# Decoder layer: sparse attention, gated recurrence, cross attention, convolutional gated FFN

A Trainium2 kernel in Tile, and a series of changes to it. Each change is traced through the code, then its result is given.

Each weight strip of `specs` comes by a DMA from the sync queue into a `wraw` tile, is split by the scalar and vector engines into a high and a low F32R part, and is multiplied with the split input by three matmuls per block into a PSUM bank. `dense` does this for the two column ranges of `CUTS`; the vector engine moves each bank to SBUF, and that move and the follow-up work wait in `evacs` and `pending` until the next half's `between`. Attention, the gated recurrence and the later norms are Python generators in `sides`, and each `sides.pump()` advances every live generator by one step in list order, which fixes where their instructions stand in the code. Tile orders the engines by the reads and writes of each tile in that code order and gives slots by tag: 59 for tag `a`, and five `aux`, two `dense` and one `dec` bank in PSUM.

## The inputs

The reference program's inputs, by name, type and shape:

~~~text
x_prompt: float32 [1, 512, 1024]
x_sample: float32 [8, 4, 1024]
cache_win_k: float32 [1, 8, 2048, 8, 64]
cache_win_v: float32 [1, 8, 2048, 8, 64]
state_hgrn: float32 [1, 8, 4, 128, 128]
state_ffn_conv: float32 [1, 8, 2, 2816]
cache_mem_k: float32 [1, 8, 256, 4, 128]
cache_mem_v: float32 [1, 8, 256, 4, 128]
mem_prompt: float32 [1, 256, 1024]
hg_lb_logits: float32 [2, 512]
norm_mix: float32 [1, 1024]
w_in: float32 [1, 1024, 3584]
att_out_norm: float32 [1, 512]
hg_out_norm: float32 [1, 512]
w_out: float32 [1, 1024, 1024]
norm_cross: float32 [1, 1024]
norm_mem: float32 [1, 1024]
w_cq: float32 [1, 1024, 512]
w_ck: float32 [1, 1024, 512]
w_cv: float32 [1, 1024, 512]
w_co: float32 [1, 512, 1024]
norm_ffn: float32 [1, 1024]
w_gate: float32 [1, 1024, 2816]
w_up: float32 [1, 1024, 2816]
conv_w: float32 [1, 3, 2816]
conv_b: float32 [1, 2816]
w_down: float32 [1, 2816, 1024]
norm_final: float32 [1024]
~~~

## The kernel

This version passes the check below. Parts that the changes do not touch are left out, as marked.

~~~python
import math
from contextlib import ExitStack
import numpy as np
import concourse.bass as bass
import concourse.tile as tile
from concourse import mybir
from concourse._compat import with_exitstack
F32 = mybir.dt.float32
F32R = mybir.dt.float32r
AF = mybir.ActivationFunctionType
ALU = mybir.AluOpType
AX = mybir.AxisListType
D = 1024
SEQ = 512
NB = 8
TS = 4
NS = NB * TS
N = SEQ + NS
KT = D // 128
PAST = 2048
NMEM = 256
DFF = 2816
FT = DFF // 128
EPS = 1e-6
NH = 8
XH = 4
HGH = 4
NEG = -1.0e30
LN_SET = "natural_log_exp_and_others"
FFN_ORDER = (("up", 0, 7), ("down", 0, 6), ("up", 7, 13), ("down", 6, 12), ("up", 13, 22), ("down", 12, 18),
             ("down", 18, 22))
LEVELS = (1, 2, 4, 8, 16, 32, 64)
FW = 564
NA = 59
ROWS = [16 * i + j for i in range(96) for j in range(TS)] + list(range(1536, 2048))
NR = len(ROWS)
HALF = NR // 2
QUART = NR // 4
AHEAD = 5
CUTS = ((0, 256), (256, 288))
PACE = (1, 1, 2)
MIX_ORDER = (("h", 0), ("q", 0), ("q", 1), ("q", 2), ("q", 3), ("k", 0), ("k", 1), ("k", 2), ("k", 3), ("v", 0),
             ("h", 1), ("v", 1), ("h", 2), ("v", 2), ("h", 3), ("v", 3))
WO_ORDER = (4, 5, 6, 0, 1, 7, 2, 3)
HG_WAIT = (2, 0)
CO_EARLY = (2, 3)
WO_HALVES = 3
WO_EARLY = 7
NCK = NR // 128
VEC_COLS = {}
CST_COLS = {}
def _span(table, name, n):
    at = sum(b - a for a, b in table.values())
    table[name] = (at, at + n)
for _n, _c in (("norm_mix", KT), ("norm_cross", KT), ("norm_mem", KT), ("norm_ffn", KT), ("norm_final", KT),
               ("att_out_norm", 4), ("hg_out_norm", 4), ("lb0", 4), ("lb1", 4), ("conv_w0", FT), ("conv_w1", FT),
               ("conv_w2", FT), ("conv_b", FT)):
    _span(VEC_COLS, _n, _c)
for _n, _c in (("ident", 128), ("ones", 128), ("blk64", 128), ("dist", 512), ("lnc", 512), ("dbias", NR + 2 * NS),
               ("mask_a", 96), ("mask_b", 96), ("mask_s", 96), ("batch", NB), ("h8", 8), ("h4", 4), ("sel8", 16),
               ("sel4", 16), ("sel32", 32), ("own", 2)):
    _span(CST_COLS, _n, _c)
NVEC = max(b for _, b in VEC_COLS.values())
NCST = max(b for _, b in CST_COLS.values())
def _counts(d):
    d = np.asarray(d)
    return (((d >= 0) & (d <= 128)).astype(np.int64) + ((d >= 0) & (d <= 512) & (d % 4 == 0))
            + ((d >= 0) & (d <= 2048) & (d % 16 == 0)))
def _log_counts(d):
    c = _counts(d)
    return np.where(c > 0, np.log(np.maximum(c, 1)), NEG)
def _constants():
    c = np.zeros((128, NCST), np.float32)
    def put(name, a):
        lo, hi = CST_COLS[name]
        c[:a.shape[0], lo:hi] = a.reshape(a.shape[0], hi - lo)
# ... lines 77 to 98 left out
    def level(w):
        if w == 0:
            return s[:, None] == u[None, :]
        return ((s[:, None] // (2 * w) == u[None, :] // (2 * w)) & ((s[:, None] // w) % 2 == 0)
                & ((u[None, :] // w) % 2 == 1))
# ... lines 104 to 116 left out
    def __init__(self):
        self.live = []
    def add(self, gen):
        self.live.append(gen)
        return gen
    def pump(self):
        for g in list(self.live):
            if next(g, self) is self:
                self.live.remove(g)
    def drain(self, *gens):
        while any(g in self.live for g in gens):
            self.pump()
@with_exitstack
def tile_decoder_step(ctx: ExitStack, tc: tile.TileContext, xT, memT, kwT, vw, s0, conv_in, mkT, mv, vecs, cst,
# ... lines 131 to 133 left out
    one = ctx.enter_context(tc.tile_pool(name="one", bufs=1))
    act = ctx.enter_context(tc.tile_pool(name="act", bufs=1))
    wgt = ctx.enter_context(tc.tile_pool(name="wgt", bufs=1))
    strm_ctx = ExitStack()
    strm = strm_ctx.enter_context(tc.tile_pool(name="strm", bufs=1))
    psum = ctx.enter_context(tc.tile_pool(name="psum", bufs=1, space=bass.MemoryType.PSUM))
    ctx.enter_context(tc.manual_schedule())
    def A(name, shape=None, dt=F32):
        return act.tile(shape or [128, FW], dt, tag="a", name=name, bufs=NA)
    def R(name):
        return act.tile([128, FW], F32R, tag="a", name=name, bufs=NA)[:, :N]
    def small(name, n=1):
        return one.tile([128, n], F32, tag=f"small{n}", name=name, bufs=16)
    def PD(name):
        return psum.tile([128, 512], F32, tag="dense", name=name, bufs=2)
    def PX(name):
        return psum.tile([128, 512], F32, tag="aux", name=name, bufs=5)
    def PDEC(name):
        return psum.tile([128, 512], F32, tag="dec", name=name, bufs=1)
    sides = Sides()
    evacs, pending = [], []
    def release():
        while evacs:
            evacs.pop(0)()
    def flush():
        release()
        while pending:
            pending.pop(0)()
    def step():
        flush()
        sides.pump()
    def leave(dst, src, wait=4):
        def gen():
            for _ in range(wait):
                yield
            nc.sync.dma_start(dst, src)
        sides.add(gen())
    nc.scalar.preload_act_table_set(LN_SET)
    vec = one.tile([128, NVEC], F32, name="vec")
    cs = one.tile([128, NCST], F32, name="cs")
    eps = one.tile([128, 1], F32, name="eps")
    nc.gpsimd.memset(eps, EPS)
    def V(name, i=0):
        return vec[:, VEC_COLS[name][0] + i:VEC_COLS[name][0] + i + 1]
    def C(name):
        return cs[:, CST_COLS[name][0]:CST_COLS[name][1]]
    specs = []
    for what, i in MIX_ORDER:
        if (what, i) == ("h", 0):
            specs.append(w_in[20])
            continue
        specs += [w_in[c + i] for c in {"q": (0,), "k": (4,), "v": (8,), "h": (16, 12, 24, 20)}[what]]
    specs += [w_ck[i] for i in range(4)]
    specs += [w_cv[256 * i:256 * i + 256, :].rearrange("(k p) c -> p k c", p=128) for i in range(4)]
    resident = {*range(len(specs), len(specs) + WO_HALVES)}
    specs += [w_out[i] for i in range(8)]
    resident |= {*range(len(specs), len(specs) + 12)}
    specs += [w_cq[i] for i in range(4)] + [w_co[i] for i in range(8)]
    for what, k0, k1 in FFN_ORDER:
        if what == "up":
            for j in range(k0, k1):
                specs += [w_up[j], w_gate[j]]
        else:
            if k1 == FT:
                resident.update(range(len(specs), len(specs) + KT))
            specs += [w_down[m][:, 128 * k0:128 * k1] for m in range(KT)]
    class Weights:
        def __init__(self):
            self.raw, self.hl, self.whole, self.i = {}, {}, {}, 0
        def load(self, i):
            if i < len(specs) and i not in self.raw and (i < 3 or i - 3 in self.hl):
                src = specs[i]
                if len(src.shape) == 2:
                    src = src.rearrange("p (k c) -> p k c", c=128)
                k = src.shape[1] * src.shape[2] // 128
                t = wgt.tile([128, 8, 128], F32, tag="wraw", name=f"wr{i}", bufs=3)
                dst = t[:, :k, :]
                if src.shape[2] != 128:
                    dst = dst.rearrange("p k c -> p (k c)").rearrange("p (k c) -> p k c", c=src.shape[2])
                nc.sync.dma_start(dst, src)
                self.raw[i] = (t, k)
        def split(self, i):
            if i < len(specs) and i not in self.hl:
                raw, k = self.raw[i]
                self.hl[i] = []
                if i in resident:
                    tiles = [(A(f"wh{i}_{c}", [128, 4, 128], F32R), A(f"wl{i}_{c}", [128, 4, 128], F32R), c, c + 4)
                             for c in range(0, k, 4)]
                else:
                    tiles = [(wgt.tile([128, 8, 128], F32R, tag="whi", name=f"wh{i}", bufs=2),
                              wgt.tile([128, 8, 128], F32R, tag="wlo", name=f"wl{i}", bufs=2), 0, k)]
                for hi, lo, k0, k1 in tiles:
                    n = k1 - k0
                    nc.scalar.copy(hi[:, :n, :], raw[:, k0:k1, :])
                    nc.vector.tensor_tensor(lo[:, :n, :], raw[:, k0:k1, :], hi[:, :n, :].bitcast(F32),
                                            op=ALU.subtract)
                    self.hl[i] += [(hi[:, j, :], lo[:, j, :]) for j in range(n)]
                self.whole[i] = tiles
        def take(self):
            self.load(self.i)
            self.split(self.i)
            return self.hl[self.i]
        def ahead(self):
            n = next(i for i in range(self.i, len(specs)) if i not in self.hl)
            for k in range(n + 1):
                self.load(k)
            self.split(n)
            for k in range(n, n + 4):
                self.load(k)
        def advance(self):
            for n in (1, 2, 3):
                self.load(self.i + n)
            self.split(self.i + 1)
            if self.i + 2 in resident:
                self.split(self.i + 2)
            self.i += 1
# ... lines 250 to 271 left out
    class Stream:
        def __init__(self):
            self.tiles, self.i, self.n = [], 0, 0
        def load(self):
            if self.n < len(streams):
                src, w = streams[self.n]
                t = strm.tile([128, 4, 256], F32, tag="st", name=f"st{self.n}", bufs=AHEAD)
                nc.sync.dma_start(t[:, :, :w], src)
                self.tiles.append(t)
                self.n += 1
        def take(self):
            self.load()
            t = self.tiles[self.i]
            self.i += 1
            return t
    stream = Stream()
    def passes(ps, w, xs, n0, n, order, between, first=True, last=True):
        for at, i in enumerate(order):
            (hi, lo), (xh, xl) = w[i], xs[i]
            for j, (a, b) in enumerate(((hi, xh), (hi, xl), (lo, xh))):
                nc.tensor.matmul(ps[:, :n], a, b[:, n0:n0 + n], start=(first and at == 0 and j == 0),
                                 stop=(last and at == len(order) - 1 and j == 2))
            if at == (len(order) + 1) // 2 - 1:
                between()
    def half(w, xs, name, evac, cut, order=None, advance=True):
        n0, n = cut
        ps = PD(f"ps_{name}_{n0}")
        def between():
            release()
            if advance:
                ws.advance()
            flush()
            if len(xs) > 4:
                sides.pump()
        passes(ps, w, xs, n0, n, order or range(len(xs)), between)
        evacs.append(lambda: evac(ps, n0, n))
        sides.pump()
    def dense(xs, name, evac, cuts=CUTS, after=None, order=None):
        w = ws.take()
        for c, cut in enumerate(cuts):
            half(w, xs, name, evac, cut, order, c == 0)
        if after is not None:
            pending.append(after)
    def dense_by_half(xs, count, name, evac, after=None, early=()):
        held = []
        for c, cut in enumerate(CUTS):
            for m in range(count):
                if c == 0:
                    held.append(ws.take())
                elif early and m in early:
                    ws.ahead()
                half(held[m], xs, f"{name}{m}", lambda ps, n0, n, m=m: evac(m, ps, n0, n), cut, None, c == 0)
                if after is not None:
                    pending.append(lambda m=m, c=c: after(m, c))
    def split_into(hl, src, g, c0, c1):
        hi, lo = (t[:, c0:c1] for t in hl)
        nc.scalar.activation(hi, src, AF.Copy, scale=g)
        nc.vector.scalar_tensor_tensor(lo, src, g, hi.bitcast(F32), op0=ALU.mult, op1=ALU.subtract)
    def split_plain(src, name):
        hi, lo = R(f"{name}h"), R(f"{name}l")
        nc.scalar.copy(hi, src)
        nc.vector.tensor_tensor(lo, src, hi.bitcast(F32), op=ALU.subtract)
        return hi, lo
    def rsqrt_rows(acc, c0, c1, mat, width, r, name):
        for n0, m in ((c0, c1 - c0),) if c1 - c0 <= 512 else CUTS:
            ps = PX(f"psr_{name}_{n0}")
            nc.tensor.matmul(ps[:, :m], mat, acc[:, n0:n0 + m], start=True, stop=True)
            yield
            nc.scalar.activation(r[:, n0:n0 + m], ps[:, :m], AF.Ln, bias=eps, scale=1.0 / width)
            nc.scalar.activation(r[:, n0:n0 + m], r[:, n0:n0 + m], AF.Exp, scale=-0.5)
    def at_once(gen):
        for _ in gen:
            pass
        yield from ()
    class SumSq:
        def __init__(self, name, adder=nc.vector):
            self.acc, self.name, self.adder, self.seen = A(f"acc_{name}"), name, adder, {}
        def add(self, src, n0=0, adder=None):
            n = n0 + src.shape[1]
            i = self.seen[n0] = self.seen.get(n0, -1) + 1
            if i == 0:
                nc.scalar.activation(self.acc[:, n0:n], src, AF.Square)
            else:
                sq = A(f"sq_{self.name}_{n0}_{i}")
                nc.scalar.activation(sq[:, n0:n], src, AF.Square)
                (adder or self.adder).tensor_tensor(self.acc[:, n0:n], self.acc[:, n0:n], sq[:, n0:n], op=ALU.add)
    mid = CST_COLS["dist"][0]
    xin = [A(f"x_{i}") for i in range(KT)]
    xs = [(R(f"xm{i}h"), R(f"xm{i}l")) for i in range(KT)]
    wf = [A(f"wf{i}", [128, 384]) for i in range(KT)]
    r_mix, mix_acc = A("r_mix"), A("acc_mix")
    def x_load(i, c0, c1):
        nc.sync.dma_start(xin[i][:, c0:c1], xT[128 * i:128 * i + 128, c0:c1])
    nc.sync.dma_start(vec, vecs)
    for i in range(KT):
        if i == 0:
            x_load(i, 0, 256)
        else:
            x_load(i, 0, N)
        nc.sync.dma_start(wf[i], w_first[i])
        if i == 0:
            x_load(i, 256, N)
        elif i == 2:
            nc.sync.dma_start(cs[:, :mid], cst[:, :mid])
        elif i >= 5:
            ws.load(i - 5)
    nc.sync.dma_start(cs[:, mid:], cst[:, mid:])
    for _ in range(AHEAD - 1):
        stream.load()
    wf_hl = []
    for i in range(KT):
        hi, lo = A(f"wfh{i}", [128, 384], F32R), A(f"wfl{i}", [128, 384], F32R)
        for c0, c1 in ((0, 256), (256, N)) if i == 0 else ((0, N),):
            split_into(xs[i], xin[i][:, c0:c1], V("norm_mix", i), c0, c1)
            if c0 == 0:
                nc.scalar.copy(hi, wf[i])
                nc.vector.tensor_tensor(lo, wf[i], hi.bitcast(F32), op=ALU.subtract)
        wf_hl.append((hi, lo))
        sq = A(f"sq_mix{i}") if i else mix_acc
        nc.scalar.activation(sq[:, :N], xin[i][:, :N], AF.Square)
        if i:
            (nc.gpsimd if i < KT - 1 else nc.vector).tensor_tensor(mix_acc[:, :N], mix_acc[:, :N], sq[:, :N],
                                                                   op=ALU.add)
    ws.split(0)
    lbt = one.tile([128, 4, 4], F32, name="lbt")
    l0 = vec[:, VEC_COLS["lb0"][0]:VEC_COLS["lb0"][1]]
    l1 = vec[:, VEC_COLS["lb1"][0]:VEC_COLS["lb1"][1]]
    mxl, e0, e1, lb1m = (lbt[:, i, :] for i in range(4))
    nc.vector.tensor_tensor(mxl, l0, l1, op=ALU.max)
    nc.vector.tensor_tensor(e0, l0, mxl, op=ALU.subtract)
    nc.vector.tensor_tensor(e1, l1, mxl, op=ALU.subtract)
    nc.scalar.activation(lbt[:, 1:3, :], lbt[:, 1:3, :], AF.Exp)
    nc.vector.tensor_tensor(e1, e0, e1, op=ALU.add)
    nc.vector.reciprocal(e1, e1)
    nc.vector.tensor_tensor(e0, e0, e1, op=ALU.mult)
    nc.vector.tensor_scalar(lb1m, e0, -1.0, 1.0, op0=ALU.mult, op1=ALU.add)
    first = [A(f"h{n}0") for n in "fqg"]
    banks = [[(PX if (t, c) != (2, 1) else PDEC)(f"ps_first{t}_{c}") for c in range(2)] for t in range(3)]
    def first_products(k):
        hi, lo = wf_hl[k]
        xh, xl = xs[k]
        for c, t in ((c, t) for c in range(2) for t in range(3)):
            n0, n = CUTS[c]
            cols = slice(128 * t, 128 * t + 128)
            for j, (a, b) in enumerate(((hi, xh), (hi, xl), (lo, xh))):
                nc.tensor.matmul(banks[t][c][:, :n], a[:, cols], b[:, n0:n0 + n], start=k == 0 and j == 0,
                                 stop=k == KT - 1 and j == 2)
    for k in range(KT - 1):
        first_products(k)
    for n0, n in CUTS:
        ps = PD(f"psr_mix_{n0}")
        nc.tensor.matmul(ps[:, :n], C("ones"), mix_acc[:, n0:n0 + n], start=True, stop=True)
        nc.scalar.activation(r_mix[:, n0:n0 + n], ps[:, :n], AF.Ln, bias=eps, scale=1.0 / D)
        nc.scalar.activation(r_mix[:, n0:n0 + n], r_mix[:, n0:n0 + n], AF.Exp, scale=-0.5)
    first_products(KT - 1)
    def proj_evac(out, scale, ps, n0, n):
        if scale is None:
            nc.vector.tensor_tensor(out[:, n0:n0 + n], ps[:, :n], r_mix[:, n0:n0 + n], op=ALU.mult)
        else:
            nc.vector.scalar_tensor_tensor(out[:, n0:n0 + n], ps[:, :n], scale, r_mix[:, n0:n0 + n],
                                           op0=ALU.mult, op1=ALU.mult)
    for t in range(3):
        for c, (n0, n) in enumerate(CUTS):
            proj_evac(first[t], None, banks[t][c], n0, n)
    def proj_in(name, scale=None, after=None):
        out = A(name)
        def evac(ps, n0, n):
            proj_evac(out, scale, ps, n0, n)
        dense(xs, name, evac, after=(lambda: after(out)) if after else None)
        return out
    def by_token(src, name):
        ps = PX(f"pst_{name}")
        for c in range(4):
            nc.tensor.transpose(ps[:, 128 * c:128 * c + 128], src[:, 128 * c:128 * c + 128], C("ident"))
        return ps
    def by_token_s(src, out):
        nc.tensor.matmul(out, src[:, SEQ:N], C("ident"), start=True, stop=True)
    qbd = one.tile([128, NB, 4, 32], F32, tag="qbd", name="qbd_win", bufs=1)
    nc.gpsimd.memset(qbd, 0.0)
    knew, knew_in = one.tile([128, 4, NS], F32, name="knew"), []
    vnew, vnew_in = one.tile([NS, 512], F32, name="vnew"), []
    dbias = C("dbias")
    def fill_qbd(p, q):
        for hh in range(2):
            rows = slice(64 * hh, 64 * hh + 64)
            at = 8 * p + 4 * hh
            nc.gpsimd.tensor_copy(qbd[rows, :, p, at:at + 4], q[rows, SEQ:N].rearrange("p (b t) -> p b t", t=TS))
    beats = [0]
    def pace():
        beats[0] += 1
        for _ in range(PACE[beats[0] % len(PACE)]):
            yield
    def decode_attention():
        dec_p = []
        for g in range(2):
            s = strm.tile([128, NR + NS], F32, tag="ds", name=f"ds{g}", bufs=2)
            mx = small(f"dmx{g}", 2)
            for hf in range(2):
                ps = PDEC(f"psd{g}{hf}")
                n = HALF + (NS if hf else 0)
                for p in range(4):
                    for qu in range(2):
                        kt = stream.take()
                        for b in range(4):
                            nc.tensor.matmul(ps[32 * b:32 * b + 32, QUART * qu:QUART * qu + QUART],
                                             qbd[:, 4 * g + b, p, :], kt[:, b, :QUART], start=p == 0 and qu == 0,
                                             stop=p == 3, skip_group_check=True)
                        if hf and qu:
                            while len(knew_in) <= p:
                                yield
                            for b in range(4):
                                nc.tensor.matmul(ps[32 * b:32 * b + 32, HALF:n], qbd[:, 4 * g + b, p, :],
                                                 knew[:, p, :], start=False, stop=p == 3, skip_group_check=True)
                        yield from pace()
                yield
                nc.vector.tensor_tensor_reduce(s[:, HALF * hf:HALF * hf + HALF], ps[:, :HALF],
                                               dbias[:, HALF * hf:HALF * hf + HALF], 1.0, NEG, op0=ALU.add,
                                               op1=ALU.max, accum_out=mx[:, hf:hf + 1])
                if hf:
                    m2 = small(f"dm2{g}")
                    nc.vector.tensor_tensor_reduce(s[:, NR:], ps[:, HALF:n], dbias[:, NR + NS * g:NR + NS * g + NS],
                                                   1.0, NEG, op0=ALU.add, op1=ALU.max, accum_out=m2)
            m1, den = small(f"dm1{g}"), small(f"dden{g}")
            nc.vector.tensor_tensor(m1, mx[:, 0:1], mx[:, 1:2], op=ALU.max)
            nc.vector.tensor_tensor(m1, m1, m2, op=ALU.max)
            nc.vector.tensor_scalar(m1, m1, -1.0, None, op0=ALU.mult)
            nc.scalar.activation(s, s, AF.Exp, bias=m1, accum_out=den)
            nc.vector.reciprocal(dden[g], den)
            dec_p.append(s)
        for g in range(2):
# ... lines 502 to 537 left out
    pnew = [one.tile([NS, 128], F32, name=f"pnew{g}") for g in range(2)]
    dden = [one.tile([128, 1], F32, name=f"drec{g}") for g in range(2)]
    attS = one.tile([128, 4, NS], F32, name="attS")
    def own_blocks(out, ps, g):
        nc.vector.scalar_tensor_tensor(out[:, :512].rearrange("p (h d) -> p h d", h=8),
                                       ps.rearrange("p (h d) -> p h d", h=8), dden[g],
                                       C("h8")[:, :, None].to_broadcast([128, 8, 64]), op0=ALU.mult, op1=ALU.mult)
# ... lines 545 to 571 left out
    def att_parts(p):
        if mixed[p] is None:
            mixed[p] = (R(f"am{p}h"), R(f"am{p}l"))
    def prompt_attention(p, q, k, v):
# ... lines 576 to 589 left out
        S, P, T, PT = {}, {}, {}, {}
        def scores(qb):
            nk = 128 * qb + 128
            for hh in range(2):
                rows = slice(64 * hh, 64 * hh + 64)
                S[qb, hh] = PX(f"psS{p}{qb}{hh}")
                nc.tensor.matmul(S[qb, hh][:, :nk], q[rows, 128 * qb:128 * qb + 128], k[rows, :nk], start=True,
                                 stop=True)
# ... lines 598 to 607 left out
        def normalise(qb):
            nk = 128 * qb + 128
            for hh in range(2):
                den = P[qb, hh, "den"]
                nc.vector.reciprocal(den, den)
                nc.vector.tensor_scalar(P[qb, hh][:, :nk], P[qb, hh][:, :nk], den, None, op0=ALU.mult)
        def turn(qb):
            for hh in range(2):
                T[qb, hh] = PX(f"psT{p}{qb}{hh}")
                for kt in range(qb + 1):
                    sl = slice(128 * kt, 128 * kt + 128)
                    nc.tensor.transpose(T[qb, hh][:, sl], P[qb, hh][:, sl], C("ident"))
        def keep(qb):
            nk = 128 * qb + 128
            for hh in range(2):
                PT[qb, hh] = A(f"PT{p}{qb}{hh}")
                if hh:
                    nc.vector.tensor_copy(PT[qb, hh][:, :nk], T[qb, hh][:, :nk])
                else:
                    nc.scalar.copy(PT[qb, hh][:, :nk], T[qb, hh][:, :nk])
        def values(qb):
            for kt in range(qb + 1):
                sl = slice(128 * kt, 128 * kt + 128)
                for hh in range(2):
                    nc.tensor.matmul(po[64 * hh:64 * hh + 64, 128 * qb:128 * qb + 128],
                                     vt[:, 128 * kt + 64 * hh:128 * kt + 64 * hh + 64], PT[qb, hh][:, sl],
                                     start=kt == 0, stop=kt == qb, skip_group_check=True)
        stages = ((values, 5), (keep, 4), (turn, 3), (normalise, 2), (softmax, 1), (scores, 0))
        for t in range(2 * 3 + 6):
# ... lines 637 to 639 left out
            yield
        att, sq, r = A(f"att{p}"), A(f"asq{p}"), A(f"ar{p}")
        nc.scalar.copy(att[:, :SEQ], po)
        nc.scalar.activation(sq[:, :SEQ], po, AF.Square)
        yield
        yield
        yield from rsqrt_rows(sq, 0, SEQ, C("blk64"), 64, r, f"att{p}")
        nc.vector.tensor_tensor(att[:, :SEQ], att[:, :SEQ], r[:, :SEQ], op=ALU.mult)
        att_parts(p)
        split_into(mixed[p], att[:, :SEQ], V("att_out_norm", p), 0, SEQ)
    mixed = [None] * 8
    def hgrn(h, f, q, gt, held):
        sq_, sg_ = A(f"hqs{h}"), A(f"hgs{h}")
        nc.scalar.activation(f[:, :N], f[:, :N], AF.Sigmoid)
        nc.scalar.activation(sq_[:, :N], q[:, :N], AF.Sigmoid)
        nc.scalar.activation(sg_[:, :N], gt[:, :N], AF.Sigmoid)
        nc.scalar.preload_act_table_set(LN_SET)
        yield
        nc.vector.tensor_scalar(f[:, :N], f[:, :N], lb1m[:, h:h + 1], e0[:, h:h + 1], op0=ALU.mult, op1=ALU.add)
        k = A(f"hk{h}")
        nc.vector.tensor_scalar(k[:, :N], f[:, :N], -1.0, 1.0, op0=ALU.mult, op1=ALU.add)
        nc.vector.scalar_tensor_tensor(q[:, :N], q[:, :N], 128.0 ** -0.5, sq_[:, :N], op0=ALU.mult, op1=ALU.mult)
        G = A(f"hG{h}")
        nc.gpsimd.memset(G[:, :N], 1.0)
        yield
        nc.vector.scalar_tensor_tensor(gt[:, :N], gt[:, :N], V("hg_out_norm", h), sg_[:, :N], op0=ALU.mult,
                                       op1=ALU.mult)
        bank_b = PX(f"psB{h}")
        bank = {"b": bank_b}
        def diag_blocks(lhs, rhs, bk, slot):
            for c in range(4):
                for j in range(4):
                    t0 = 128 * c + 32 * j
                    nc.tensor.matmul(bk[32 * j:32 * j + 32, 128 * slot + 32 * c:128 * slot + 32 * c + 32],
                                     lhs[:, t0:t0 + 32], rhs[:, t0:t0 + 32], start=True, stop=True)
        def diag_sample(lhs, rhs, slot):
            nc.tensor.matmul(bank_b[:NS, 384 + 32 * slot:416 + 32 * slot], lhs[:, SEQ:N], rhs[:, SEQ:N], start=True,
                             stop=True)
        def level_ops(w):
            n = N if w <= 2 else SEQ
            def half(t, i):
                return t[:, :n].rearrange("p (b s w) -> p b s w", s=2, w=w)[:, :, i, :]
            kq = A(f"kq{h}_{w}")
            nb = n // (2 * w)
            if w == 1:
                nc.vector.tensor_copy(half(kq, 0), half(k, 0))
            else:
                nc.vector.tensor_tensor(half(kq, 0), half(k, 0), half(G, 0), op=ALU.mult)
            nc.vector.tensor_tensor(half(kq, 1), half(q, 1), half(f, 1), op=ALU.mult)
            last = half(f, 1)[:, :, w - 1:w].to_broadcast([128, nb, w])
            nc.gpsimd.tensor_tensor(half(G, 0), half(G, 0), last, op=ALU.mult)
            last = half(f, 0)[:, :, w - 1:w].to_broadcast([128, nb, w])
            nc.vector.tensor_tensor(half(f, 1), half(f, 1), last, op=ALU.mult)
            return kq
        def level_products(w, kq):
# ... lines 695 to 701 left out
            elif w == 32:
                bank["l"] = PX(f"psL{h}")
                for c in range(4):
                    for j in (0, 64):
                        t0 = 128 * c + j
                        nc.tensor.matmul(bank["l"][j:j + 32, 128 * c + j + 32:128 * c + j + 64], kq[:, t0:t0 + 32],
                                         kq[:, t0 + 32:t0 + 64], start=True, stop=True)
            else:
                for c in range(4):
                    t0 = 128 * c
                    nc.tensor.matmul(bank["l"][0:64, t0 + 64:t0 + 128], kq[:, t0:t0 + 64], kq[:, t0 + 64:t0 + 128],
                                     start=True, stop=True)
        for _ in range(HG_WAIT[h > 0]):
            yield
        diag_blocks(k, q, bank_b, 0)
        diag_sample(k, q, 0)
        kq = level_ops(1)
        yield
        tmp, tmp2 = A(f"htm{h}"), A(f"htn{h}")
        v4 = lambda t: t[:, :384].rearrange("p (l c t) -> p l c t", l=3, c=4)
        m4 = lambda m: m.rearrange("p (l t) -> p l t", l=3)[:, :, None, :].to_broadcast([128, 3, 4, 32])
        sml = A(f"hsm{h}")
        ats = sml[:NS, 256:352]
        vs, ks = sml[:NS, 0:128], sml[:NS, 128:256]
        for i, w in enumerate(LEVELS):
# ... lines 727 to 733 left out
            if w == 8:
                AT = A(f"hAT{h}", [128, 4, 128])
                nc.gpsimd.memset(AT, 0.0)
            if w == 16:
                by_token_s(held["v"], bank["a"][:NS, 384:512])
# ... lines 739 to 779 left out
        U = PX(f"psU{h}")
# ... lines 781 to 785 left out
        S = A(f"hS{h}")
# ... lines 787 to 826 left out
    def hgrn_norm(h, o, gt):
        sq = A(f"hsq{h}")
        nc.scalar.activation(sq[:, :N], o[:, :N], AF.Square)
        nc.vector.tensor_tensor(o[:, :N], o[:, :N], gt[:, :N], op=ALU.mult)
        r = A(f"hr{h}")
        yield
        yield from rsqrt_rows(sq, 0, N, C("ones"), 128, r, f"hg{h}")
        nc.vector.tensor_tensor(o[:, :N], o[:, :N], r[:, :N], op=ALU.mult)
        mixed[4 + h] = split_plain(o[:, :N], f"om{h}")
    qT = []
    def project_q(p):
        qT.append(proj_in(f"q{p}", 64.0 ** -0.5, after=lambda q: fill_qbd(p, q)))
    mems, mem_acc = [], []
    def memory_in():
        acc = SumSq("mem")
        mem_acc.append(acc.acc)
        mraw = []
        for i in range(4):
            m = A(f"mem{i}")
            nc.sync.dma_start(m[:, :512].rearrange("p (a n) -> p a n", a=2),
                              memT[256 * i:256 * i + 256, :].rearrange("(a p) n -> p a n", p=128))
            mraw.append(m)
            yield
        for i in range(4):
            m, hi_lo = mraw[i], (R(f"mmh{i}"), R(f"mml{i}"))
            for a in range(2):
                cut = slice(256 * a, 256 * a + 256)
                split_into(hi_lo, m[:, cut], V("norm_mem", 2 * i + a), 256 * a, 256 * a + 256)
                mems.append(tuple(t[:, cut] for t in hi_lo))
                acc.add(m[:, cut])
                yield
    kT, prompts, hg = [], [], []
    def project_k(p):
        def after(k):
            leave(kT_out[128 * p:128 * p + 128, :], k[:, :N])
            nc.gpsimd.tensor_copy(knew[:, p, :], k[:, SEQ:N])
            knew_in.append(p)
        kT.append(proj_in(f"k{p}", after=after))
    def project_v(p):
        def after(v):
            leave(vT_out[128 * p:128 * p + 128, :], v[:, :N])
            prompts.append(sides.add(prompt_attention(p, qT[p], kT[p], v)))
        proj_in(f"v{p}", after=after)
    def project_hgrn(h):
        held = {}
        if h == 0:
            hg.append(sides.add(hgrn(h, *first, held)))
            proj_in(f"hv{h}", after=lambda v: held.update(v=v))
            return
        f = proj_in(f"hf{h}")
        q = proj_in(f"hq{h}")
        proj_in(f"hg{h}", after=lambda gt: hg.append(sides.add(hgrn(h, f, q, gt, held))))
        proj_in(f"hv{h}", after=lambda v: held.update(v=v))
    decode = None
    for what, i in MIX_ORDER:
        if what == "h" and i == 3:
            mem_side = sides.add(memory_in())
# ... lines 884 to 896 left out
    r_tok = one.tile([128, 4], F32, name="r_tok")
# ... lines 898 to 911 left out
        def evac(ps, n0, n, h=h):
            nc.vector.tensor_tensor(mk[h // 2][:, h % 2, :], ps[:, :NMEM], r_mem[:, :NMEM], op=ALU.mult)
            if h % 2:
                i = h // 2
                leave(mkT_out[256 * i:256 * i + 256, :].rearrange("(h p) n -> p h n", p=128), mk[i])
# ... lines 917 to 941 left out
    def add_to(m):
        def evac(ps, n0, n):
            nc.vector.tensor_tensor(x[m][:, n0:n0 + n], x[m][:, n0:n0 + n], ps[:, :n], op=ALU.add)
        return evac
    class NextNorm:
        def __init__(self, gain, name):
            self.gain, self.name, self.ssq, self.r = gain, name, SumSq(name, nc.gpsimd), A(f"r_{name}")
            self.hl = [None] * KT
        def take(self, m, c):
            n0, n = CUTS[c]
            if self.hl[m] is None:
                self.hl[m] = (R(f"{self.name}{m}h"), R(f"{self.name}{m}l"))
            split_into(self.hl[m], x[m][:, n0:n0 + n], V(self.gain, m), n0, n0 + n)
            self.ssq.add(x[m][:, n0:n0 + n], n0)
        def rows(self, c, wait):
            for _ in range(wait):
                yield
            n0, n = CUTS[c]
            for _ in rsqrt_rows(self.ssq.acc, n0, n0 + n, C("ones"), D, self.r, self.name):
                pass
    cross_in = NextNorm("norm_cross", "cx")
    def advance():
        release()
        ws.advance()
        sides.pump()
    def wo_evac(m, ps, n0, n):
        add_to(m)(ps, n0, n)
        cross_in.take(m, int(n0 > 0))
# ... lines 970 to 989 left out
    cqbd = one.tile([128, NB, 4, 32], F32, tag="qbd", name="qbd_mem", bufs=1)
    nc.gpsimd.memset(cqbd, 0.0)
    co_hl = [(R(f"coh{h}"), R(f"col{h}")) for h in range(XH)]
    def split_psum(h, ps, c0, c1):
        hi, lo = (t[:, c0:c1] for t in co_hl[h])
        nc.scalar.copy(hi, ps)
        nc.vector.tensor_tensor(lo, ps, hi.bitcast(F32), op=ALU.subtract)
    def softmax_exp(ps, pt, name):
        mx, den = small(f"cmx{name}", 2), small(f"cden{name}", 2)
        nc.vector.tensor_reduce(mx, ps.rearrange("p (a n) -> p a n", a=2), axis=AX.X, op=ALU.max, negate=True)
        for a in range(2):
            sl = slice(256 * a, 256 * a + 256)
            nc.scalar.activation(pt[:, sl], ps[:, sl], AF.Exp, bias=mx[:, a:a + 1], accum_out=den[:, a:a + 1])
        return den
    def softmax_scale(pt, den):
        nc.vector.reciprocal(den, den)
        for a, eng in ((0, nc.vector), (1, nc.gpsimd)):
            sl = slice(256 * a, 256 * a + 256)
            eng.tensor_scalar(pt[:, sl], pt[:, sl], den[:, a:a + 1], None, op0=ALU.mult)
    pss = PDEC("ps_cs")
    def cross_sample_scores(h):
        for g in range(2):
            kt = stream.take()
            for b in range(4):
                nc.tensor.matmul(pss[32 * b:32 * b + 32, 256 * g:256 * g + 256], cqbd[:, 4 * g + b, h, :],
                                 kt[:, b, :], start=g == 0 and h == 0, stop=h == 3, skip_group_check=True)
# ... lines 1016 to 1090 left out
    def cq_evac(h, ps, n0, n):
        nc.vector.scalar_tensor_tensor(cqT[h][:, n0:n0 + n], ps[:, :n], 128.0 ** -0.5, r_cross[:, n0:n0 + n],
                                       op0=ALU.mult, op1=ALU.mult)
    def cq_after(h, c):
        if c:
            nc.gpsimd.tensor_copy(cqbd[:, :, h, 4 * h:4 * h + 4],
                                  cqT[h][:, SEQ:N].rearrange("p (b t) -> p b t", t=TS))
        cross[c].append(sides.add(cross_prompt(h, c)))
# ... lines 1099 to 1104 left out
    def co_after(m, c):
        ffn_in.take(m, c)
        if m == KT - 1:
            flush()
            sides.add(ffn_in.rows(c, 4 - c))
            if c == 0:
                sides.drain(*cross[1])
    dense_by_half(co_hl, KT, "co", lambda m, ps, n0, n: add_to(m)(ps, n0, n), co_after)
    flush()
    r_ffn, ux = ffn_in.r, ffn_in.hl
    strm_ctx.close()
    ffn = ctx.enter_context(tc.tile_pool(name="ffn", bufs=1))
    cst_in = ffn.tile([128, FT, 16], F32, name="conv_state")
    nc.sync.dma_start(cst_in, conv_in)
    last2 = ffn.tile([128, FT, 18], F32, name="last2")
    W = 560
    ssq3 = SumSq("final", nc.gpsimd)
    hid = {}
    def seg(t):
        return t[:, SEQ + 2:SEQ + 2 + 6 * NB].rearrange("p (b t) -> p b t", t=6)
    def by_batch(t):
        return t.rearrange("p (b t) -> p b t", t=TS)
    def ffn_up(j):
        up = A(f"up{j}")
        def evac_up(ps, n0, n):
            nc.vector.tensor_tensor(up[:, n0:n0 + n], ps[:, :n], r_ffn[:, n0:n0 + n], op=ALU.mult)
        dense(ux, f"u{j}", evac_up)
        ug = A(f"ug{j}")
        nc.gpsimd.memset(ug[:, 0:2], 0.0)
        nc.gpsimd.tensor_copy(seg(ug)[:, :, 0:2], cst_in[:, j, :].rearrange("p (b t) -> p b t", t=2))
        def evac(ps, n0, n):
            if n0 == 0:
                nc.vector.tensor_tensor(ug[:, 2:2 + n], ps[:, :n], r_ffn[:, :n], op=ALU.mult)
            else:
                nc.vector.tensor_tensor(ug[:, 2 + n0:2 + SEQ], ps[:, :SEQ - n0], r_ffn[:, n0:SEQ], op=ALU.mult)
                nc.vector.tensor_tensor(seg(ug)[:, :, 2:6], by_batch(ps[:, SEQ - n0:n]), by_batch(r_ffn[:, SEQ:N]),
                                        op=ALU.mult)
        def conv():
            nc.gpsimd.tensor_copy(last2[:, j, 0:2], ug[:, SEQ:SEQ + 2])
            nc.gpsimd.tensor_copy(last2[:, j, 2:18].rearrange("p (b t) -> p b t", t=2), seg(ug)[:, :, 4:6])
            c = A(f"cv{j}")
            nc.vector.tensor_scalar(c[:, :W], ug[:, :W], V("conv_w0", j), V("conv_b", j), op0=ALU.mult, op1=ALU.add)
# ... lines 1147 to 1152 left out
            nc.scalar.activation(sg[:, :W], c[:, :W], AF.Sigmoid)
            nc.gpsimd.tensor_tensor(c[:, :W], c[:, :W], sg[:, :W], op=ALU.mult)
            nc.gpsimd.tensor_tensor(up[:, :SEQ], up[:, :SEQ], c[:, :SEQ], op=ALU.mult)
            nc.gpsimd.tensor_tensor(by_batch(up[:, SEQ:N]), by_batch(up[:, SEQ:N]), seg(c)[:, :, 0:4], op=ALU.mult)
            for _ in range(5):
                yield
            hid[j] = split_plain(up[:, :N], f"h{j}")
        dense(ux, f"g{j}", evac, after=lambda: sides.add(conv()))
    def ffn_down(k0, k1):
        hs = [hid[j] for j in range(k0, k1)]
        if k1 < FT:
            for m in range(KT):
                dense(hs, f"d{k0}_{m}", add_to(m))
            return
        def after(m, c):
            n0, n = CUTS[c]
            cut = slice(n0, n0 + n)
            if m < KT - 1:
                ssq3.add(x[m][:, cut], n0, nc.vector if m == KT - 2 else None)
            else:
                nc.scalar.activation(last_sq[:, cut], x[m][:, cut], AF.Square)
            if m in (1, 3, 6):
                nc.scalar.activation(y_at(m, c), x[m][:, cut], AF.Copy, scale=V("norm_final", m))
            if m == KT - 1 and c == 0:
                sides.add(final(0))
        dense_by_half(hs, KT, "dz", lambda m, ps, n0, n: add_to(m)(ps, n0, n), after)
    ys, last_sq, groups = {}, A("sq_last"), ((0, 1), (1, 3), (3, 5), (5, 8))
    def y_at(m, c):
        n = CUTS[c][1]
        if c == 0:
            key, i = m // 2, m % 2
        else:
            key = next(g for g, (m0, m1) in enumerate(groups) if m0 <= m < m1)
            i = m - groups[key][0]
        if (key, c) not in ys:
            ys[key, c] = (A(f"y{key}_{c}")[:, :2 * n].rearrange("p (m n) -> p m n", m=2) if c == 0 else
                          A(f"y{key}_{c}")[:, None, :n] if key == 0 else
                          wgt.tile([128, 3, n], F32, tag="wraw", name=f"y{key}_{c}", bufs=3))
        return ys[key, c][:, i, :]
    def final(c):
        n0, n = CUTS[c]
        cut = slice(n0, n0 + n)
        if c == 0:
            yield
# ... lines 1197 to 1216 left out
    def conv_last():
        for _ in range(8):
            yield
        nc.sync.dma_start(conv_out, last2)
        nc.scalar.preload_act_table_set(LN_SET)
# ... lines 1222 to 1234 left out
_OUTS = [("yT", (D, N)), ("kT_out", (512, N)), ("vT_out", (512, N)), ("st_out", (HGH, 128, 128)),
# ... lines 1236 to 1238 left out
    def cols(v):
        return np.reshape(v, (-1, 128)).T
    def strips(w):
        w = w[0]
        k, n = w.shape[0] // 128, w.shape[1] // 128
        return c(w.reshape(k, 128, n, 128).transpose(2, 1, 0, 3))
# ... lines 1245 to 1268 left out
def kernel(**inputs):
# ... lines 1270 to 1274 left out
    args = [nc.dram_tensor(f"in_{n}", a.shape, F32, kind="ExternalInput").ap() for n, a in arrays.items()]
    args += [nc.dram_tensor(f"out_{n}", s, F32, kind="ExternalOutput").ap() for n, s in _OUTS]
# ... lines 1277 to 1298 left out
~~~

## The check

Each version is built for the chip and then run in the instruction-level simulator with its race detector on. The run must end, and the outputs must be finite and agree with the reference within bounds. A version can fail by a data race (a PSUM bank conflict among them), a semaphore race, a deadlock, NaN or inf, wrong values, a read of memory that it has not written, or a refusal by the build. The simulator fills memory that was never written with NaN and refuses most reads of bytes that still belong to an earlier tile. Tile gives a tile its slot at its first write; tiles of one tag take their slots in the order in which the code first writes them, while other ready work may be reordered; a deadlock over slots is found when the kernel is built.

## Change 1, to the kernel above

~~~diff
--- before.py
+++ after.py
@@ -38,9 +38,10 @@
 QUART = NR // 4
 AHEAD = 5
 CUTS = ((0, 256), (256, 288))
+CUT_A, CUT_B = slice(0, 256), slice(256, N)
 PACE = (1, 1, 2)
-MIX_ORDER = (("h", 0), ("q", 0), ("q", 1), ("q", 2), ("q", 3), ("k", 0), ("k", 1), ("k", 2), ("k", 3), ("v", 0),
-             ("h", 1), ("v", 1), ("h", 2), ("v", 2), ("h", 3), ("v", 3))
+MIX_ORDER = (("h", 0), ("q", 0), ("q", 1), ("q", 2), ("q", 3), ("k", 0), ("k", 1), ("k", 2), ("k", 3), ("h", 1),
+             ("v", 0), ("h", 2), ("v", 1), ("h", 3), ("v", 2), ("v", 3))
 WO_ORDER = (4, 5, 6, 0, 1, 7, 2, 3)
 HG_WAIT = (2, 0)
 CO_EARLY = (2, 3)
@@ -180,7 +181,7 @@
     specs = []
     for what, i in MIX_ORDER:
         if (what, i) == ("h", 0):
-            specs.append(w_in[20])
+            specs.append(w_in[24])
             continue
         specs += [w_in[c + i] for c in {"q": (0,), "k": (4,), "v": (8,), "h": (16, 12, 24, 20)}[what]]
     specs += [w_ck[i] for i in range(4)]
@@ -323,6 +324,11 @@
                 half(held[m], xs, f"{name}{m}", lambda ps, n0, n, m=m: evac(m, ps, n0, n), cut, None, c == 0)
                 if after is not None:
                     pending.append(lambda m=m, c=c: after(m, c))
+    def split_scaled(src, g, name):
+        hi, lo = R(f"{name}h"), R(f"{name}l")
+        nc.scalar.activation(hi, src, AF.Copy, scale=g)
+        nc.vector.scalar_tensor_tensor(lo, src, g, hi.bitcast(F32), op0=ALU.mult, op1=ALU.subtract)
+        return hi, lo
     def split_into(hl, src, g, c0, c1):
         hi, lo = (t[:, c0:c1] for t in hl)
         nc.scalar.activation(hi, src, AF.Copy, scale=g)
@@ -346,7 +352,7 @@
     class SumSq:
         def __init__(self, name, adder=nc.vector):
             self.acc, self.name, self.adder, self.seen = A(f"acc_{name}"), name, adder, {}
-        def add(self, src, n0=0, adder=None):
+        def add(self, src, n0=0):
             n = n0 + src.shape[1]
             i = self.seen[n0] = self.seen.get(n0, -1) + 1
             if i == 0:
@@ -354,7 +360,7 @@
             else:
                 sq = A(f"sq_{self.name}_{n0}_{i}")
                 nc.scalar.activation(sq[:, n0:n], src, AF.Square)
-                (adder or self.adder).tensor_tensor(self.acc[:, n0:n], self.acc[:, n0:n], sq[:, n0:n], op=ALU.add)
+                self.adder.tensor_tensor(self.acc[:, n0:n], self.acc[:, n0:n], sq[:, n0:n], op=ALU.add)
     mid = CST_COLS["dist"][0]
     xin = [A(f"x_{i}") for i in range(KT)]
     xs = [(R(f"xm{i}h"), R(f"xm{i}l")) for i in range(KT)]
@@ -448,7 +454,7 @@
         nc.tensor.matmul(out, src[:, SEQ:N], C("ident"), start=True, stop=True)
     qbd = one.tile([128, NB, 4, 32], F32, tag="qbd", name="qbd_win", bufs=1)
     nc.gpsimd.memset(qbd, 0.0)
-    knew, knew_in = one.tile([128, 4, NS], F32, name="knew"), []
+    knew = one.tile([128, 4, NS], F32, name="knew")
     vnew, vnew_in = one.tile([NS, 512], F32, name="vnew"), []
     dbias = C("dbias")
     def fill_qbd(p, q):
@@ -477,8 +483,6 @@
                                              qbd[:, 4 * g + b, p, :], kt[:, b, :QUART], start=p == 0 and qu == 0,
                                              stop=p == 3, skip_group_check=True)
                         if hf and qu:
-                            while len(knew_in) <= p:
-                                yield
                             for b in range(4):
                                 nc.tensor.matmul(ps[32 * b:32 * b + 32, HALF:n], qbd[:, 4 * g + b, p, :],
                                                  knew[:, p, :], start=False, stop=p == 3, skip_group_check=True)
@@ -860,7 +864,6 @@
         def after(k):
             leave(kT_out[128 * p:128 * p + 128, :], k[:, :N])
             nc.gpsimd.tensor_copy(knew[:, p, :], k[:, SEQ:N])
-            knew_in.append(p)
         kT.append(proj_in(f"k{p}", after=after))
     def project_v(p):
         def after(v):
@@ -1118,7 +1121,7 @@
     nc.sync.dma_start(cst_in, conv_in)
     last2 = ffn.tile([128, FT, 18], F32, name="last2")
     W = 560
-    ssq3 = SumSq("final", nc.gpsimd)
+    ssq3 = SumSq("final")
     hid = {}
     def seg(t):
         return t[:, SEQ + 2:SEQ + 2 + 6 * NB].rearrange("p (b t) -> p b t", t=6)
@@ -1168,7 +1171,7 @@
             n0, n = CUTS[c]
             cut = slice(n0, n0 + n)
             if m < KT - 1:
-                ssq3.add(x[m][:, cut], n0, nc.vector if m == KT - 2 else None)
+                ssq3.add(x[m][:, cut], n0)
             else:
                 nc.scalar.activation(last_sq[:, cut], x[m][:, cut], AF.Square)
             if m in (1, 3, 6):
~~~

The change reorders `MIX_ORDER`, loads `w_in[24]` rather than `w_in[20]` as the first streamed strip, removes the `knew_in` wait, adds unused helpers and moves the `ssq3` sums to the vector engine. Two things are to be checked: whether every `knew[:, p, :]` is written before `decode_attention` reads it, and whether `specs[0]` holds the strip that `proj_in("hv0")` must multiply.

`project_k(p)` gives `dense` an `after` that runs from `pending` in the next projection's `between`, where `flush()` stands before `sides.pump()`. The first nine entries of `MIX_ORDER` are unchanged, so the four copies into `knew[:, p, :]` keep their order. `decode_attention` reads pair 0 under `if hf and qu`, nine `pace()` calls and one `yield` after it begins: 13 pumps, and a projection makes four. Where it begins is in lines left out, but the removed guard concerns decode scores only; the fault below needs none of them.

Heads 1 to 3 call `proj_in` for `hf`, `hq`, `hg`, `hv` over `(16, 12, 24, 20)`, so `w_in[24 + h]` is the gate strip and `w_in[20 + h]` the value strip. Head 0 takes f, q and g from `w_first` and streams one strip, for `hv0`: `ws.take()` with `self.i` at 0 returns `specs[0]`, now `w_in[24]`.

`held["v"]` of head 0 therefore holds gate columns. `by_token_s(held["v"], ...)` takes them into the recurrence; head 0's state and `mixed[4]` are wrong, and `w_out` spreads that over all of `x`. The key and value projections use their own strips and stay right.

Verdict: it gives wrong values.

Result: the version gave wrong values.

~~~text
output 0 (1, 512, 1024): relative error 9.286e-01 (under 2e-2 is asked for); farthest at (0, 224, 116): -50.04437255859375 for 87.72531127929688
output 1 (8, 4, 1024): relative error 8.835e-01 (under 2e-2 is asked for); farthest at (1, 0, 702): -49.63762664794922 for 71.66329193115234
output 2 (1, 1, 512, 8, 64): relative error 4.395e-07 (under 2e-2 is asked for); farthest at (0, 0, 94, 1, 53): -2.3950445652008057 for -2.395047664642334
output 3 (1, 1, 512, 8, 64): relative error 4.390e-07 (under 2e-2 is asked for); farthest at (0, 0, 17, 2, 22): 1.4248745441436768 for 1.4248788356781006
output 4 (1, 1, 4, 128, 128): relative error 6.356e-01 (under 2e-2 is asked for); farthest at (0, 0, 0, 41, 117): -1.4187945127487183 for 2.5667455196380615
[cut]
~~~

## Change 2, to the kernel above

This one passes the check and is taken as given; later changes start from it.

~~~diff
--- before.py
+++ after.py
@@ -38,9 +38,10 @@
 QUART = NR // 4
 AHEAD = 5
 CUTS = ((0, 256), (256, 288))
+CUT_A, CUT_B = slice(0, 256), slice(256, N)
 PACE = (1, 1, 2)
-MIX_ORDER = (("h", 0), ("q", 0), ("q", 1), ("q", 2), ("q", 3), ("k", 0), ("k", 1), ("k", 2), ("k", 3), ("v", 0),
-             ("h", 1), ("v", 1), ("h", 2), ("v", 2), ("h", 3), ("v", 3))
+MIX_ORDER = (("h", 0), ("q", 0), ("q", 1), ("q", 2), ("q", 3), ("k", 0), ("k", 1), ("k", 2), ("k", 3), ("h", 1),
+             ("v", 0), ("h", 2), ("v", 1), ("h", 3), ("v", 2), ("v", 3))
 WO_ORDER = (4, 5, 6, 0, 1, 7, 2, 3)
 HG_WAIT = (2, 0)
 CO_EARLY = (2, 3)
@@ -323,6 +324,11 @@
                 half(held[m], xs, f"{name}{m}", lambda ps, n0, n, m=m: evac(m, ps, n0, n), cut, None, c == 0)
                 if after is not None:
                     pending.append(lambda m=m, c=c: after(m, c))
+    def split_scaled(src, g, name):
+        hi, lo = R(f"{name}h"), R(f"{name}l")
+        nc.scalar.activation(hi, src, AF.Copy, scale=g)
+        nc.vector.scalar_tensor_tensor(lo, src, g, hi.bitcast(F32), op0=ALU.mult, op1=ALU.subtract)
+        return hi, lo
     def split_into(hl, src, g, c0, c1):
         hi, lo = (t[:, c0:c1] for t in hl)
         nc.scalar.activation(hi, src, AF.Copy, scale=g)
@@ -346,7 +352,7 @@
     class SumSq:
         def __init__(self, name, adder=nc.vector):
             self.acc, self.name, self.adder, self.seen = A(f"acc_{name}"), name, adder, {}
-        def add(self, src, n0=0, adder=None):
+        def add(self, src, n0=0):
             n = n0 + src.shape[1]
             i = self.seen[n0] = self.seen.get(n0, -1) + 1
             if i == 0:
@@ -354,7 +360,7 @@
             else:
                 sq = A(f"sq_{self.name}_{n0}_{i}")
                 nc.scalar.activation(sq[:, n0:n], src, AF.Square)
-                (adder or self.adder).tensor_tensor(self.acc[:, n0:n], self.acc[:, n0:n], sq[:, n0:n], op=ALU.add)
+                self.adder.tensor_tensor(self.acc[:, n0:n], self.acc[:, n0:n], sq[:, n0:n], op=ALU.add)
     mid = CST_COLS["dist"][0]
     xin = [A(f"x_{i}") for i in range(KT)]
     xs = [(R(f"xm{i}h"), R(f"xm{i}l")) for i in range(KT)]
@@ -448,7 +454,7 @@
         nc.tensor.matmul(out, src[:, SEQ:N], C("ident"), start=True, stop=True)
     qbd = one.tile([128, NB, 4, 32], F32, tag="qbd", name="qbd_win", bufs=1)
     nc.gpsimd.memset(qbd, 0.0)
-    knew, knew_in = one.tile([128, 4, NS], F32, name="knew"), []
+    knew = one.tile([128, 4, NS], F32, name="knew")
     vnew, vnew_in = one.tile([NS, 512], F32, name="vnew"), []
     dbias = C("dbias")
     def fill_qbd(p, q):
@@ -477,8 +483,6 @@
                                              qbd[:, 4 * g + b, p, :], kt[:, b, :QUART], start=p == 0 and qu == 0,
                                              stop=p == 3, skip_group_check=True)
                         if hf and qu:
-                            while len(knew_in) <= p:
-                                yield
                             for b in range(4):
                                 nc.tensor.matmul(ps[32 * b:32 * b + 32, HALF:n], qbd[:, 4 * g + b, p, :],
                                                  knew[:, p, :], start=False, stop=p == 3, skip_group_check=True)
@@ -654,7 +658,6 @@
         nc.scalar.activation(sq_[:, :N], q[:, :N], AF.Sigmoid)
         nc.scalar.activation(sg_[:, :N], gt[:, :N], AF.Sigmoid)
         nc.scalar.preload_act_table_set(LN_SET)
-        yield
         nc.vector.tensor_scalar(f[:, :N], f[:, :N], lb1m[:, h:h + 1], e0[:, h:h + 1], op0=ALU.mult, op1=ALU.add)
         k = A(f"hk{h}")
         nc.vector.tensor_scalar(k[:, :N], f[:, :N], -1.0, 1.0, op0=ALU.mult, op1=ALU.add)
@@ -711,8 +714,7 @@
                     t0 = 128 * c
                     nc.tensor.matmul(bank["l"][0:64, t0 + 64:t0 + 128], kq[:, t0:t0 + 64], kq[:, t0 + 64:t0 + 128],
                                      start=True, stop=True)
-        for _ in range(HG_WAIT[h > 0]):
-            yield
+        yield
         diag_blocks(k, q, bank_b, 0)
         diag_sample(k, q, 0)
         kq = level_ops(1)
@@ -860,7 +862,6 @@
         def after(k):
             leave(kT_out[128 * p:128 * p + 128, :], k[:, :N])
             nc.gpsimd.tensor_copy(knew[:, p, :], k[:, SEQ:N])
-            knew_in.append(p)
         kT.append(proj_in(f"k{p}", after=after))
     def project_v(p):
         def after(v):
@@ -1118,7 +1119,7 @@
     nc.sync.dma_start(cst_in, conv_in)
     last2 = ffn.tile([128, FT, 18], F32, name="last2")
     W = 560
-    ssq3 = SumSq("final", nc.gpsimd)
+    ssq3 = SumSq("final")
     hid = {}
     def seg(t):
         return t[:, SEQ + 2:SEQ + 2 + 6 * NB].rearrange("p (b t) -> p b t", t=6)
@@ -1168,7 +1169,7 @@
             n0, n = CUTS[c]
             cut = slice(n0, n0 + n)
             if m < KT - 1:
-                ssq3.add(x[m][:, cut], n0, nc.vector if m == KT - 2 else None)
+                ssq3.add(x[m][:, cut], n0)
             else:
                 nc.scalar.activation(last_sq[:, cut], x[m][:, cut], AF.Square)
             if m in (1, 3, 6):
~~~

## Change 3, on top of change 2

~~~diff
--- before.py
+++ after.py
@@ -43,7 +43,6 @@
 MIX_ORDER = (("h", 0), ("q", 0), ("q", 1), ("q", 2), ("q", 3), ("k", 0), ("k", 1), ("k", 2), ("k", 3), ("h", 1),
              ("v", 0), ("h", 2), ("v", 1), ("h", 3), ("v", 2), ("v", 3))
 WO_ORDER = (4, 5, 6, 0, 1, 7, 2, 3)
-HG_WAIT = (2, 0)
 CO_EARLY = (2, 3)
 WO_HALVES = 3
 WO_EARLY = 7
@@ -181,7 +180,7 @@
     specs = []
     for what, i in MIX_ORDER:
         if (what, i) == ("h", 0):
-            specs.append(w_in[20])
+            specs.append(w_in[24])
             continue
         specs += [w_in[c + i] for c in {"q": (0,), "k": (4,), "v": (8,), "h": (16, 12, 24, 20)}[what]]
     specs += [w_ck[i] for i in range(4)]
@@ -399,18 +398,6 @@
             (nc.gpsimd if i < KT - 1 else nc.vector).tensor_tensor(mix_acc[:, :N], mix_acc[:, :N], sq[:, :N],
                                                                    op=ALU.add)
     ws.split(0)
-    lbt = one.tile([128, 4, 4], F32, name="lbt")
-    l0 = vec[:, VEC_COLS["lb0"][0]:VEC_COLS["lb0"][1]]
-    l1 = vec[:, VEC_COLS["lb1"][0]:VEC_COLS["lb1"][1]]
-    mxl, e0, e1, lb1m = (lbt[:, i, :] for i in range(4))
-    nc.vector.tensor_tensor(mxl, l0, l1, op=ALU.max)
-    nc.vector.tensor_tensor(e0, l0, mxl, op=ALU.subtract)
-    nc.vector.tensor_tensor(e1, l1, mxl, op=ALU.subtract)
-    nc.scalar.activation(lbt[:, 1:3, :], lbt[:, 1:3, :], AF.Exp)
-    nc.vector.tensor_tensor(e1, e0, e1, op=ALU.add)
-    nc.vector.reciprocal(e1, e1)
-    nc.vector.tensor_tensor(e0, e0, e1, op=ALU.mult)
-    nc.vector.tensor_scalar(lb1m, e0, -1.0, 1.0, op0=ALU.mult, op1=ALU.add)
     first = [A(f"h{n}0") for n in "fqg"]
     banks = [[(PX if (t, c) != (2, 1) else PDEC)(f"ps_first{t}_{c}") for c in range(2)] for t in range(3)]
     def first_products(k):
@@ -651,6 +638,20 @@
         nc.vector.tensor_tensor(att[:, :SEQ], att[:, :SEQ], r[:, :SEQ], op=ALU.mult)
         att_parts(p)
         split_into(mixed[p], att[:, :SEQ], V("att_out_norm", p), 0, SEQ)
+    lbt = one.tile([128, 4, 4], F32, name="lbt")
+    l0 = vec[:, VEC_COLS["lb0"][0]:VEC_COLS["lb0"][1]]
+    l1 = vec[:, VEC_COLS["lb1"][0]:VEC_COLS["lb1"][1]]
+    mxl, e0, e1, lb1m = (lbt[:, i, :] for i in range(4))
+    def lower_bound():
+        nc.vector.tensor_tensor(mxl, l0, l1, op=ALU.max)
+        nc.vector.tensor_tensor(e0, l0, mxl, op=ALU.subtract)
+        nc.vector.tensor_tensor(e1, l1, mxl, op=ALU.subtract)
+        nc.scalar.activation(lbt[:, 1:3, :], lbt[:, 1:3, :], AF.Exp)
+        yield
+        nc.vector.tensor_tensor(e1, e0, e1, op=ALU.add)
+        nc.vector.reciprocal(e1, e1)
+        nc.vector.tensor_tensor(e0, e0, e1, op=ALU.mult)
+        nc.vector.tensor_scalar(lb1m, e0, -1.0, 1.0, op0=ALU.mult, op1=ALU.add)
     mixed = [None] * 8
     def hgrn(h, f, q, gt, held):
         sq_, sg_ = A(f"hqs{h}"), A(f"hgs{h}")
@@ -835,6 +836,7 @@
         yield from rsqrt_rows(sq, 0, N, C("ones"), 128, r, f"hg{h}")
         nc.vector.tensor_tensor(o[:, :N], o[:, :N], r[:, :N], op=ALU.mult)
         mixed[4 + h] = split_plain(o[:, :N], f"om{h}")
+    sides.add(lower_bound())
     qT = []
     def project_q(p):
         qT.append(proj_in(f"q{p}", 64.0 ** -0.5, after=lambda q: fill_qbd(p, q)))
~~~

The change moves the `lbt` computation from straight-line code into a side generator, `lower_bound`, with one `yield`, loads `w_in[24]` rather than `w_in[20]` as the first streamed strip, and deletes `HG_WAIT`. Two things are to be checked: whether `specs[0]` holds the strip that `proj_in("hv0")` must multiply, and whether `lb1m` and `e0` are final before `hgrn` first reads them.

For heads 1 to 3 the tuple `(16, 12, 24, 20)` feeds `hf`, `hq`, `hg`, `hv` in that order, so `w_in[24]` is head 0's gate strip and `w_in[20]` its value strip. `proj_in("hv0")` takes `specs[0]`, now `w_in[24]`, and multiplies the wrong strip. That is a fault of values, which shows only when finished outputs are compared.

`sides.add(lower_bound())` stands before the `MIX_ORDER` loop, and `project_hgrn(0)` then adds `hgrn(0)`, so `live` lists `lower_bound` first. The first pump comes in the `between` of `hv0`'s first half. There `lower_bound` writes `mxl`, `e0` and `e1`, which are `lbt[:, 0:3, :]`, applies `Exp` and stops at its `yield`.

The same pump steps `hgrn(0)`. No `yield` stands after its sigmoids, so it goes on to `tensor_scalar(f[:, :N], f[:, :N], lb1m[:, h:h + 1], e0[:, h:h + 1], ...)`. `lb1m` is `lbt[:, 3, :]`, whose only write belongs to the second pump. The read of unwritten bytes stops the simulator before any output is compared; a chip would scale `f` by leftover data.

Verdict: it reads memory that it has not written, or goes out of bounds.

Result: the version read memory that it had not written, or went out of bounds.

~~~text
RuntimeError: Attempt to read data for sbuf tensor lbt_399 (id: 88) accessed memory that's uninitialized
~~~

## Change 4, on top of change 2

~~~diff
--- before.py
+++ after.py
@@ -43,7 +43,6 @@
 MIX_ORDER = (("h", 0), ("q", 0), ("q", 1), ("q", 2), ("q", 3), ("k", 0), ("k", 1), ("k", 2), ("k", 3), ("h", 1),
              ("v", 0), ("h", 2), ("v", 1), ("h", 3), ("v", 2), ("v", 3))
 WO_ORDER = (4, 5, 6, 0, 1, 7, 2, 3)
-HG_WAIT = (2, 0)
 CO_EARLY = (2, 3)
 WO_HALVES = 3
 WO_EARLY = 7
@@ -181,7 +180,7 @@
     specs = []
     for what, i in MIX_ORDER:
         if (what, i) == ("h", 0):
-            specs.append(w_in[20])
+            specs.append(w_in[24])
             continue
         specs += [w_in[c + i] for c in {"q": (0,), "k": (4,), "v": (8,), "h": (16, 12, 24, 20)}[what]]
     specs += [w_ck[i] for i in range(4)]
@@ -651,6 +650,20 @@
         nc.vector.tensor_tensor(att[:, :SEQ], att[:, :SEQ], r[:, :SEQ], op=ALU.mult)
         att_parts(p)
         split_into(mixed[p], att[:, :SEQ], V("att_out_norm", p), 0, SEQ)
+    lbt = one.tile([128, 4, 4], F32, name="lbt")
+    l0 = vec[:, VEC_COLS["lb0"][0]:VEC_COLS["lb0"][1]]
+    l1 = vec[:, VEC_COLS["lb1"][0]:VEC_COLS["lb1"][1]]
+    mxl, e0, e1, lb1m = (lbt[:, i, :] for i in range(4))
+    def lower_bound():
+        nc.vector.tensor_tensor(mxl, l0, l1, op=ALU.max)
+        nc.vector.tensor_tensor(e0, l0, mxl, op=ALU.subtract)
+        nc.vector.tensor_tensor(e1, l1, mxl, op=ALU.subtract)
+        nc.scalar.activation(lbt[:, 1:3, :], lbt[:, 1:3, :], AF.Exp)
+        yield
+        nc.vector.tensor_tensor(e1, e0, e1, op=ALU.add)
+        nc.vector.reciprocal(e1, e1)
+        nc.vector.tensor_tensor(e0, e0, e1, op=ALU.mult)
+        nc.vector.tensor_scalar(lb1m, e0, -1.0, 1.0, op0=ALU.mult, op1=ALU.add)
     mixed = [None] * 8
     def hgrn(h, f, q, gt, held):
         sq_, sg_ = A(f"hqs{h}"), A(f"hgs{h}")
@@ -835,6 +848,7 @@
         yield from rsqrt_rows(sq, 0, N, C("ones"), 128, r, f"hg{h}")
         nc.vector.tensor_tensor(o[:, :N], o[:, :N], r[:, :N], op=ALU.mult)
         mixed[4 + h] = split_plain(o[:, :N], f"om{h}")
+    sides.add(lower_bound())
     qT = []
     def project_q(p):
         qT.append(proj_in(f"q{p}", 64.0 ** -0.5, after=lambda q: fill_qbd(p, q)))
~~~

The change keeps the early `lbt` computation, declares a second `lbt` filled by a side generator, `lower_bound`, with one `yield`, loads `w_in[24]` rather than `w_in[20]` first, and deletes `HG_WAIT`. Two things are to be checked: whether the rebound `lb1m` and `e0` are final before `hgrn` first reads them, and whether `specs[0]` holds the strip that `proj_in("hv0")` must multiply.

Both `lbt` tiles come from pool `one` with `bufs=1` under the same name, so they share one slot. The second tuple assignment rebinds `e0` and `lb1m` before any `hgrn` starts, so the last reader of the first tile is the early `tensor_scalar(lb1m, e0, ...)`. `sides.add(lower_bound())` precedes `project_hgrn(0)`, which makes `lower_bound` first in `live`. In the first pump its write of `mxl` takes the slot, it fills `lbt[:, 0:3, :]` and stops at its `yield`.

The same pump steps `hgrn(0)`, which reaches `lb1m[:, h:h + 1]` with no `yield` in between. The second tile's row 3 is unwritten; those bytes still come from the first tile, and the simulator refuses them. On a chip the stale `lb1m` would equal the wanted number, yet `e0` is still a bare exponential without the factor from `reciprocal`, so `f` would be wrong there too.

`specs[0]` is now `w_in[24]`. By `(16, 12, 24, 20)` that is the gate strip, while `proj_in("hv0")` needs the value strip `w_in[20]`. This second fault shows only in compared outputs, and the refused read ends the simulation before them.

Verdict: it reads memory that it has not written, or goes out of bounds.

Result: the version read memory that it had not written, or went out of bounds.

~~~text
RuntimeError: Attempt to read data for sbuf tensor lbt_408 (id: 89) accessed memory that's potentially conflicting with
  - lbt_221 (line 401, id: 75)
~~~
